# A change to a kernel

A Trainium2 kernel in Tile for eight cores. Each change is traced through the code before it is run; then its result is given, and at the end why.

## The inputs

From the reference program:

~~~python
D_MODEL = 1024
BATCH = 1
SEQ = 256
DEPTH = 2
POOL_WINDOWS = (2, 4, 8, 16)
POOL_GROUPS = len(POOL_WINDOWS)
POOL_GROUP_DIM = D_MODEL // POOL_GROUPS
POOL_WIDTH = POOL_GROUPS * POOL_GROUP_DIM
ATTN_GROUPS = ((128, 1), (512, 4), (2048, 16))
HEADS_PER_GROUP = 4
N_HEADS = HEADS_PER_GROUP * len(ATTN_GROUPS)
HEAD_DIM = D_MODEL // 8
ATTN_WIDTH = N_HEADS * HEAD_DIM
ATTN_OUT = HEADS_PER_GROUP * HEAD_DIM
Q_BLOCK = 64
NEG_INF = -1e30
N_BUCKETS = 32
MAX_DISTANCE = 1024
D_FF = ((8 * D_MODEL // 3 + 255) // 256) * 256
CONV_WIDTH = 3
EPS = 1e-6
SPLITS = [int(s) for s in np.cumsum([POOL_WIDTH, ATTN_WIDTH, ATTN_WIDTH, ATTN_WIDTH, D_MODEL])]
IN_WIDTH = POOL_WIDTH + 3 * ATTN_WIDTH + 2 * D_MODEL
kernel_name = "hybrid_pool_dilated_attn_convffn_encoder"
_drawn_inputs = setup_float32
def setup_float32(seed: int = 0) -> dict:
    key = jax.random.key(0)
    ks = jax.random.split(key, 16)
    f32 = jnp.float32
    def nrm(k, shape, scale):
        return jax.random.normal(k, shape, f32) * scale
    return {
        "x": nrm(ks[0], (BATCH, SEQ, D_MODEL), 1.0),
        "w_in": nrm(ks[1], (DEPTH, D_MODEL, IN_WIDTH), D_MODEL ** -0.5),
        "w_pool": nrm(ks[2], (DEPTH, POOL_GROUPS, POOL_GROUP_DIM, POOL_GROUP_DIM), POOL_GROUP_DIM ** -0.5),
        "pool_scale": 1.0 + nrm(ks[3], (DEPTH, POOL_WIDTH), 0.02),
        "w_a": nrm(ks[4], (DEPTH, POOL_WIDTH, D_MODEL), POOL_WIDTH ** -0.5),
        "w_b": nrm(ks[5], (DEPTH, ATTN_OUT, D_MODEL), ATTN_OUT ** -0.5),
        "w_o": nrm(ks[6], (DEPTH, D_MODEL, D_MODEL), D_MODEL ** -0.5),
        "norm1": 1.0 + nrm(ks[7], (DEPTH, D_MODEL), 0.02),
        "norm2": 1.0 + nrm(ks[8], (DEPTH, D_MODEL), 0.02),
        "w_up": nrm(ks[9], (DEPTH, D_MODEL, 2 * D_FF), D_MODEL ** -0.5),
        "conv_w": nrm(ks[10], (DEPTH, CONV_WIDTH, D_FF), CONV_WIDTH ** -0.5),
        "conv_b": nrm(ks[11], (DEPTH, D_FF), 0.01),
        "w_down": nrm(ks[12], (DEPTH, D_FF, D_MODEL), D_FF ** -0.5),
        "rel_bias": nrm(ks[13], (N_BUCKETS, N_HEADS), 0.2),
        "norm_f": 1.0 + nrm(ks[14], (D_MODEL,), 0.02),
    }
def setup_float32(seed=0):
    import zlib
    import numpy as np
    out = dict(_drawn_inputs(seed))
    spreads = {}
    factors = {'pool_scale': 4.464,
     'norm1': 3.899,
     'norm2': 2.82,
     'conv_b': 8.0,
     'rel_bias': 3.55,
     'norm_f': 2.887}
    for name, (base, spread) in spreads.items():
        noise = np.random.default_rng([zlib.crc32(name.encode()), seed]).standard_normal(out[name].shape)
        drawn = base * np.exp(spread * noise) if base else spread * noise
        out[name] = __import__('jax').numpy.asarray(drawn.astype(out[name].dtype))
    for name, factor in factors.items():
        out[name] = (out[name] * factor).astype(out[name].dtype)
    return out
def setup_inputs():
    return {k: jnp.asarray(v).astype(jnp.bfloat16) for k, v in setup_float32(0).items()}
~~~

## The kernel

This version passes the check below. Lines that stand in the diff are not repeated here, as marked.

~~~python
import numpy as np
import ml_dtypes
import concourse.bass as bass
from concourse import mybir
from concourse import replica_groups as rg
A = mybir.ActivationFunctionType
OP = mybir.AluOpType
AX = mybir.AxisListType
BF = mybir.dt.bfloat16
F32 = mybir.dt.float32
GROUPS = [list(range(8))]
P = 128
S = 256
D = 1024
DFF = 2816
FC = DFF // 8
FT = [(0, 128), (128, 128), (256, 96)]
NEG = -1.0e30
EPS = 1e-6
ALL8 = ("core_a", "core_b", "hbm")
WINDOWS = (2, 4, 8, 16)
def input_shard_spec():
    return {
        "w_pool": (None, ("core_a", "core_b"), None, "hbm"),
        "pool_scale": (None, ALL8),
        "w_a": (None, None, ALL8),
        "w_b": (None, None, ALL8),
        "w_o": (None, ALL8, None),
        "w_down": (None, ALL8, None),
        "conv_w": (None, None, ALL8),
        "conv_b": (None, ALL8),
    }
def _buckets(rel):
    n = -rel
    half = 16
    ret = (n < 0).astype(np.int32) * half
    n = np.abs(n)
    max_exact = 8
    large = max_exact + (np.log(np.maximum(n, 1) / max_exact)
                         / np.log(1024 / max_exact) * (half - max_exact)).astype(np.int32)
    large = np.minimum(large, half - 1)
    return (ret + np.where(n < max_exact, n, large)).astype(np.int32)
def _onehot():
    out = np.zeros((2, 33, 4, 256), np.float32)
    x = np.arange(255) - 127
    for p in range(2):
        ds = [2 * x - p, 2 * x + 1 - p, 2 * x, 2 * x]
        ok = [np.abs(ds[0]) <= 64, np.abs(ds[1]) <= 64, ds[2] % 4 == 0, ds[3] % 16 == 0]
        for b in range(4):
            bk = np.where(ok[b], _buckets(ds[b]), 32)
            out[p, bk, b, np.arange(255)] = 1.0
            out[p, 32, b, 255] = 1.0
    return out.astype(ml_dtypes.bfloat16)
def _pool_mats():
    perm = np.concatenate([np.arange(0, S, 2), np.arange(1, S, 2)])
    out = np.zeros((4, S, S), np.float32)
    i = np.arange(S)
    for g, w in enumerate(WINDOWS):
        lo = np.clip(i - w // 2, 0, S)
        hi = np.clip(i - w // 2 + w, 0, S)
        t = np.zeros((S, S), np.float32)
        for r in range(S):
            t[lo[r]:hi[r], r] = 1.0 / (hi[r] - lo[r])
            t[r, r] -= 1.0
        out[g] = t[perm][:, perm]
    return out.astype(ml_dtypes.bfloat16)
def kernel(tc, ins, outs):
# ... lines 68 to 75 stand in the diff
        tc.sbuf_pool(name="wt", bufs=1) as wp,
        tc.sbuf_pool(name="sb", bufs=1) as sb,
        tc.sbuf_pool(name="tmp", bufs=2) as tmp,
        tc.sbuf_pool(name="xb", bufs=2) as xb,
        tc.psum_pool(name="ps", bufs=8) as pp,
        tc.tile_pool(name="dr", bufs=1, space=bass.MemoryType.DRAM) as drp,
    ):
        def ps(dt=F32, n=512):
            return pp.tile([P, n], dt, name="ps", tag="ps")
        gates = {}
        def gate_on(ins, key):
            if key and key in gates:
# ... lines 88 to 113 stand in the diff
        WI = [wp.tile([P, 8, 8 * P], BF, name=f"wi{l}", tag=f"wi{l}") for l in range(2)]
        CT0, CT1, CT2, CW, CV0, CGP, CGA = [i * P for i in (0, 1, 2, 3, 5, 6, 7)]
        WPO = [wp.tile([P, 2, P], BF, name=f"wpo{l}") for l in range(2)]
        WA = [wp.tile([P, 8, P], BF, name=f"wa{l}") for l in range(2)]
        WB = [wp.tile([P, 4, P], BF, name=f"wb{l}") for l in range(2)]
        WO = [wp.tile([P, D], BF, name=f"wo{l}") for l in range(2)]
        WU = [wp.tile([P, 8, 2, FC], BF, name=f"wu{l}") for l in range(2)]
        WD = [wp.tile([P, 3, D], BF, name=f"wd{l}") for l in range(2)]
        tmat = wp.tile([P, 2, S], BF, name="tmat")
        chain = []
        def load(out_, in_, gate=None):
            ins_ = nc.sync.dma_start(out=out_, in_=in_)
            if gate:
                gate_on(ins_, gate)
            if len(chain) >= 3:
                tc.add_manual_dep(ins_.ins, chain[-3], mybir.DependencyInfo(mybir.DependencyClass.Sync, mybir.DependencyReason.DATA), reason="three loads in flight")
            chain.append(ins_.ins.name)
# ... lines 131 to 139 stand in the diff
        def load_mid(l, gate=None):
            load(WA[l][:], ins["w_a"][l].rearrange("(k p) f -> p k f", p=P), gate)
            load(WB[l][:], ins["w_b"][l].rearrange("(k p) f -> p k f", p=P), gate)
            load(WO[l][:], ins["w_o"][l], gate)
        def load_up(l, j, gate=None):
            load(WU[l][:, :, j, :], ins["w_up"][l].rearrange("(k p) f -> p k f", p=P)[:, :, bass.ds(spid * FC + j * DFF, FC)], gate)
        def load_down(l, gate=None):
            for i, (o, n) in enumerate(FT):
                load(WD[l][0:n, i, :], ins["w_down"][l, o:o + n, :], gate)
        def window_mid0():
            load_up(0, 1, "mid0")
        def window_up0():
            load_down(0, "up0")
            load_in(1, 0, 4, "up0")
        def window_in1():
            load_in(1, 4, 8, "in1")
            load_pool(1, "in1")
            load_mid(1, "in1")
        def window_up1():
            load_up(1, 1, "up1")
            load_down(1, "up1")
        hooks = {
            "mid0": window_mid0,
            "up0": window_up0,
            "in1": window_in1,
            "mid1": lambda: load_up(1, 0, "mid1"),
            "up1": window_up1,
        }
        def on_gate(key, ins):
# ... lines 169 to 183 stand in the diff
        nc.sync.dma_start(out=cwt[0:6, :], in_=ins["conv_w"][:, :, :].rearrange("l w f -> (l w) f"))
        nc.sync.dma_start(out=cwt[6:8, :], in_=ins["conv_b"][:, :])
        load(xo[:], ins["x"][0].rearrange("(a i two) d -> two a i d", two=2, a=4)[bass.ds(nc.sync.snap(spid // 4), 1), bass.ds(nc.sync.snap(spid % 4), 1), :, :].rearrange("o q i d -> (o q i) d"))
        load_mid(0)
        load_up(0, 0)
        ones = wp.tile([P, P], BF, name="ones")
        nc.vector.memset(ones[:], 1.0)
        one32 = wp.tile([P, 1], F32, name="one32")
        nc.vector.memset(one32[:], 1.0)
        eps = wp.tile([P, 1], F32, name="eps")
        nc.vector.memset(eps[:], EPS)
        scr = wp.tile([P, 1], F32, name="scr")
        def preload(func, after=None):
# ... lines 197 to 211 stand in the diff
        hank = wp.tile([P, 4, P], BF, name="hank")
        base = tvd[:]
        hsrc = bass.AP(tensor=base.tensor, offset=base.offset, ap=[[1, P], [256, 4], [1, P]])
        nc.gpsimd.dma_start(out=hank[:], in_=hsrc)
        cw = wp.tile([P, 3, 8], F32, name="cw")
        h0 = sb.tile([P, 256], F32, name="h0")
        cd = [wp.tile([P, 3, 3, P], BF, name=f"cd{l}") for l in range(2)]
        def conv_diags(l):
            for i, (o, n) in enumerate(FT):
# ... lines 221 to 225 stand in the diff
                nc.tensor.transpose(pt[0:n, i * 8:(i + 1) * 8], cwt[:, o:o + n], ident[0:8, 0:8])
                nc.vector.tensor_copy(cw[0:n, i, :], pt[0:n, i * 8:(i + 1) * 8])
            pt = ps(BF, 1024)
            for k in range(8):
                nc.tensor.transpose(pt[:, k * 32:(k + 1) * 32], xo[:, k * P:(k + 1) * P], ident[0:32, 0:32])
            nc.vector.tensor_copy(h0[:], pt[:, 0:256])
        xg0 = sb.tile([P, 2, 8, P], BF, name="xg0")
        diag = sb.tile([P, 2, P], F32, name="diag")
        onesf = sb.tile([P, P], F32, name="onesf")
        nc.vector.memset(onesf[:], 1.0)
        ssq = sb.tile([P, 2], F32, name="ssq")
        junk = sb.tile([P, 2, D], BF, name="junk")
        rsc0 = sb.tile([P, 2], F32, name="rsc0")
        rs0 = sb.tile([P, 256], F32, name="rs0")
        preload(A.Sqrt)
# ... lines 241 to 247 stand in the diff
        nc.scalar.activation(rsc0[:], ssq[:], A.Sqrt, scale=1.0 / D, bias=eps[:])
# ... lines 249 to 281 stand in the diff
            sps = ps()
            for i in range(NP):
# ... lines 284 to 297 stand in the diff
            r_ = tmp.tile([P, 32], F32, name="r_")
            rq = tmp.tile([P, 32], F32, name="rq")
            nc.scalar.activation(rq[:], sps[:, 0:32], A.Sqrt, scale=1.0 / D, bias=eps[:])
            nc.vector.reciprocal(r_[:], rq[:])
# ... lines 302 to 309 stand in the diff
            parts = []
            for hb in range(NP):
                part = xb.tile([P, 8, MB, 32], BF, name=f"part{tag}{hb}", tag=f"part{hb}")
                for i in range(MB):
                    if given:
                        pt = given(hb * MB + i)
                    else:
                        pt = ps()[:, 0:256]
                        mms(pt, hb * MB + i)
                    dst = part[:, :, i, :]
                    src = pt.rearrange("p (s t) -> p s t", t=32)
                    if i % 2 == 0:
                        nc.vector.tensor_copy(dst, src)
                    else:
                        nc.scalar.copy(dst, src)
                parts.append(part)
            return parts
        def mixer(l, xc, full, rs, h):
            wi = WI[l]
            par = lambda k: xc[:, bass.ds(tp1, 1), k, :].rearrange("p o t -> p (o t)")
            def proj_T(dst_ps, col):
                for k in range(8):
                    nc.tensor.matmul(dst_ps, wi[:, k, col:col + P], full(k), start=(k == 0), stop=(k == 7))
            comb = tmp.tile([P, 2, 3, 256], BF, name="comb")
# ... lines 334 to 340 stand in the diff
                        mine = t[:, arm.logical % 2]
                        cc.remote_dma(mine, mine, remote_sem=cc.sems[i], pid=pe.peer_pid, routing_id=pe.peer_routing_id, dma_engine_mask=pe.peer_dma_mask)
                    cc.wait_inc(cc.sems[i], 16, acquire=[t[:]])
                qk_scale = float(P) ** -0.25
                pa, pb = ps(), ps()
                proj_T(pa[:, 0:256], CT0)
                if l == 0:
                    spread_rs0()
                proj_T(pa[:, 256:512], CT1)
                proj_T(pb[:, 0:256], CT2)
                t2 = lambda e: comb[:, bass.ds(e, 1), 2, :].rearrange("p o t -> p (o t)")
                for i_ in range(2):
                    nc.vector.scalar_tensor_tensor(comb[:, bass.ds(vp, 1), i_, :].rearrange("p o t -> p (o t)"), pa[:, i_ * 256:(i_ + 1) * 256], qk_scale, rs, OP.mult, OP.mult)
                nc.vector.scalar_tensor_tensor(t2(vp), pb[:, 0:256], qk_scale, rs, OP.mult, OP.mult)
                if l:
                    rsc = tmp.tile([P, 2], F32, name="rsc")
                    prs = ps()
                    for j in range(2):
                        nc.tensor.matmul(prs[:, j:j + 1], rs[0:1, j * P:(j + 1) * P], one32[0:1, :], start=True, stop=True)
                    nc.vector.tensor_copy(rsc[:], prs[:, 0:2])
                else:
                    rsc = rsc0
                rscp = tmp.tile([P, 1], F32, name="rscp")
                nc.vector.tensor_copy(rscp[:], rsc[:, bass.ds(vp, 1)])
                to_peer(comb, 0)
                pu, pv = ps(), ps()
                for j in range(2):
                    for k in range(8):
                        nc.tensor.matmul(pu[:, j * 256:(j + 1) * 256], xc[:, j, k, :], wi[:, k, CW:CW + 256], start=(k == 0), stop=(k == 7))
                for k in range(8):
                    nc.tensor.matmul(pv[:, 0:P], par(k), wi[:, k, CV0:CV0 + P], start=(k == 0), stop=(k == 7))
                for j in range(2):
                    nc.scalar.activation(uvv[:, bass.ds(ap_, 1), 2 * j:2 * j + 2, :].rearrange("p o a t -> p (o a t)"), pu[:, j * 256:(j + 1) * 256],
                                         A.Copy, scale=rsc[:, j:j + 1])
                nc.vector.tensor_scalar(uvv[:, bass.ds(vp, 1), 4, :].rearrange("p o t -> p (o t)"), pv[:, 0:P],
                                        rscp[:], None, OP.mult)
# ... lines 377 to 383 stand in the diff
                nmx = tmp.tile([P, 1], F32, name="nmx")
                nc.vector.reduce_max(nmx[:], lg[:], axis=AX.X, negate=True)
                pr = tmp.tile([P, 512], BF, name="pr")
                ssum = tmp.tile([P, 1], F32, name="ssum")
                nc.scalar.activation(pr[:], lg[:], A.Exp, bias=nmx[:], accum_out=ssum[:])
# ... lines 389 to 395 stand in the diff
                    proj_T(pg[:, 0:256], c)
                    gin = tmp.tile([P, 256], BF, name="tgf")
                    nc.vector.tensor_tensor(gin[:], pg[:, 0:256], rs, OP.mult)
                    nc.scalar.activation(tg[:, i, :], gin[:], A.Tanh, scale=0.5)
                if l:
                    gate(0, CGP)
                pl = tmp.tile([P, 2, 256], BF, name="pl")
                pp_ = ps()
                for ct in range(2):
                    for j in range(2):
                        nc.tensor.matmul(pp_[:, ct * 256:(ct + 1) * 256], uvv[:, 0, 2 * j + ct, :], tmat[:, j, :], start=(j == 0), stop=(j == 1))
                nc.scalar.copy(pl[:], pp_[:].rearrange("p (c t) -> p c t", c=2))
                po2 = ps()
                for ct in range(2):
                    nc.tensor.matmul(po2[:, 0:256], WPO[l][:, ct, :], pl[:, ct, :], start=(ct == 0), stop=(ct == 1))
                pot = tmp.tile([P, 256], BF, name="pot")
                nc.scalar.activation(pot[:], po2[:, 0:256], A.Copy, scale=gv[:, 40 + l:41 + l])
                inc = cc.remote_dma_broadcast_einops(ag_p[:], pot[:], remote_sem=cc.sems[2], repeat="R p f -> S p R f")
                cc.wait_inc(cc.sems[2], inc, acquire=[ag_p[:]])
                pt = ps()
                for b in range(4):
                    nc.tensor.matmul(pt[:, b * P:(b + 1) * P], pr[:, b * P:(b + 1) * P], dg[:], start=True, stop=True)
                pT = tmp.tile([P, 4, P], BF, name="pT")
                nc.vector.tensor_copy(pT[:], pt[:].rearrange("p (b t) -> p b t", b=4))
                po = ps()
                vop = [uvv[:, 0, 4, :], uvv[:, 1, 4, :]] + [
                    uvv[:, 1, 0:4, :].rearrange("p (j c) t -> p j c t", j=2)[:, bass.ds(tp1, 1), c, :].rearrange("p o t -> p (o t)") for c in range(2)]
                for b in range(4):
                    nc.tensor.matmul(po[:, 0:P], vop[b], pT[:, b, :], start=(b == 0), stop=(b == 3))
                at = tmp.tile([P, P], BF, name="at")
                nc.vector.tensor_copy(at[:], po[:, 0:P])
                inc = cc.remote_dma_broadcast_einops(ag_a[:], at[:], remote_sem=cc.sems[3], repeat="R p f -> S p R f")
                cc.wait_inc(cc.sems[3], inc, acquire=[ag_a[:]])
                if not l:
                    gate(0, CGP)
                    late_setup()
# ... lines 432 to 453 stand in the diff
                o, n = FT[i]
                for k in ks:
                    mm = nc.tensor.matmul(dst[0:n, 0:256], WU[l][:, k, j, o:o + n], full(k), start=(k == 0), stop=(k == 7))
                    if k == 0 and i == 0 and j == 0:
                        on_gate(f"up{l}", mm)
            def conv(i):
                o, n = FT[i]
                asb = tmp.tile([P, 258], BF, name="asb")
                nc.gpsimd.memset(asb[:, 0:1], 0.0)
                nc.gpsimd.memset(asb[:, 257:258], 0.0)
                nc.vector.tensor_tensor(asb[0:n, P + 1:257], pa[i][0:n, 0:P], rs[0:n, 0:P], OP.mult)
                nc.vector.tensor_tensor(asb[0:n, 1:P + 1], pa[i][0:n, P:256], rs[0:n, P:256], OP.mult)
                pc = ps()
                for tap in (0, 2, 1):
                    if tap == 1:
                        nc.tensor.matmul(pc[0:n, 0:P], cd[l][0:n, i, 1, 0:n], asb[0:n, P + 1:257], start=False, stop=False)
                        nc.tensor.matmul(pc[0:n, P:256], cd[l][0:n, i, 1, 0:n], asb[0:n, 1:P + 1], start=False, stop=True)
                    else:
                        src = asb[0:n, tap // 2:tap // 2 + 257]
                        src = bass.AP(tensor=src.tensor, offset=src.offset, ap=[list(src.ap[0]), [P + 1, 2], [1, P]])
                        nc.tensor.matmul(pc[0:n, 0:256], cd[l][0:n, i, tap, 0:n], src, start=(tap == 0), stop=False)
                ge = tmp.tile([P, 256], BF, name="ge", bufs=3)
                nc.scalar.activation(ge[0:n, :], pc[0:n, 0:256], A.Gelu_apprx_tanh, bias=cw[0:n, i, 6 + l:7 + l])
                ges[i] = ge
            def gate(i):
                o, n = FT[i]
                pgr = tmp.tile([P, 256], BF, name="pgr")
                nc.vector.tensor_tensor(pgr[0:n, :], pg[i][0:n, 0:256], rs[0:n, :], OP.mult)
# ... lines 482 to 510 stand in the diff
        for i in range(NP):
            for j in range(2):
                src = xr[i][:, 4 * j:4 * j + 4, :].rearrange("p r (m t) -> p m r t", t=32)
                dst = xc[:, j, MB * i:MB * i + MB, :].rearrange("p m (r t) -> p m r t", t=32)
                cp = nc.vector.tensor_copy(dst, src)
                if i == NP - 1 and j == 0:
                    on_gate("in1", cp)
        h, full, xr, rs = mixer(1, xc, full, rs, h)
        xs, r_ = ffn(1, full, rs, h)
        xn = sb.tile([P, 8, 32], BF, name="xn")
# ... lines 521 to 527 stand in the diff
        fin = wp.tile([P, 8, 8 * P], BF, name="fin", tag="wi0")[0:32]
        with tc.collective(replica_groups=GROUPS, shared_outs=[fin], sems=1) as cc:
            inc = cc.remote_dma_broadcast_einops(fin, on[:], remote_sem=cc.sems[0], repeat="R p f -> S p R f")
            cc.wait_inc(cc.sems[0], inc, acquire=[fin])
        ov = out[0].rearrange("(a i two) d -> two a i d", two=2, a=4)
        for two in range(2):
            eng = nc.sync if two == 0 else nc.scalar
            eng.dma_start(out=ov[two].rearrange("a i d -> i a d"), in_=fin[:, 4 * two:4 * two + 4, :])
~~~

## The check

Each version is built for the chip and then run in the instruction-level simulator with its race detector on. The run must end, and the outputs must be finite and agree with the reference within bounds. A version can fail by a data race, a semaphore race, a deadlock, NaN or inf, wrong values, a read of memory that it has not written, or a refusal by the build. The simulator fills memory that was never written with NaN and refuses most reads of bytes that still belong to an earlier tile. Tile gives a tile its slot at its first write; tiles of one tag take their slots in the order in which the code first writes them, while other ready work may be reordered; a deadlock over slots is found when the kernel is built.

## Change 1, to the kernel above

~~~diff
--- before.py
+++ after.py
@@ -68,8 +68,7 @@
     nc = tc.nc
     out = outs[0]
     ident_np = np.eye(P, dtype=np.float32).astype(ml_dtypes.bfloat16)
-    c_id = nc.inline_tensor(ident_np, name="c_id")
-    c_anti = nc.inline_tensor(np.ascontiguousarray(ident_np[::-1]), name="c_anti")
+    c_id = nc.inline_tensor(np.concatenate([ident_np, ident_np[::-1]], axis=1), name="c_id")
     c_hot = nc.inline_tensor(_onehot(), name="c_hot")
     c_pool = nc.inline_tensor(_pool_mats(), name="c_pool")
     with (
@@ -88,26 +87,24 @@
                 tc.add_manual_dep(ins.ins, gates[key], mybir.DependencyInfo(mybir.DependencyClass.Sync, mybir.DependencyReason.DATA), reason="load window")
             return ins
         xf = sb.tile([P, 2, D], BF, name="xf")
-        ident = wp.tile([P, P], BF, name="ident")
-        anti = wp.tile([P, P], BF, name="anti")
+        idt = wp.tile([P, 2 * P], BF, name="idt")
+        ident, anti = idt[:, 0:P], idt[:, P:2 * P]
         for j in range(2):
             nc.scalar.dma_start(out=xf[64 * j:64 * j + 64], in_=ins["x"][0].rearrange("(q i two) d -> q i two d", two=2, q=2)[j])
-        nc.scalar.dma_start(out=ident[:], in_=c_id[:, :])
+        nc.scalar.dma_start(out=idt[:], in_=c_id[:, :])
         spid = nc.sync.partition_id()
         sh = nc.sync.snap(spid // 2)
         sp = nc.sync.snap(spid % 2)
-        shp = nc.sync.snap(sh * sp)
-        cw0 = nc.s_assert_within(nc.sync.snap(sh * 256 - shp * P + sp * 4608), 0, 7552)
-        cw1 = nc.s_assert_within(nc.sync.snap(sh * 256 - shp * P + sp * 4992 + P), 0, 7552)
         vp = nc.vector.snap(nc.vector.partition_id() % 2)
         apid = nc.scalar.partition_id()
         ap_ = nc.scalar.snap(apid % 2)
-        ah = nc.scalar.snap(apid // 2)
         tpid = nc.tensor.partition_id()
+        th = nc.tensor.snap(tpid // 2)
         tp1 = nc.tensor.snap(tpid % 2)
-        rb = wp.tile([33, 3], BF, name="rb")
-        hot = wp.tile([33, 4, 256], BF, name="hot")
-        sm = sb.tile([42, P], BF, name="sm")
+        rb = wp.tile([33, 12], BF, name="rb")
+        hot = wp.tile([33, 2, 1024], BF, name="hot")
+        sm2 = sb.tile([26, P], BF, name="sm2")
+        sm = sb.tile([16, P], BF, name="sm")
         cwt = sb.tile([8, FC], BF, name="cwt")
         xo = sb.tile([32, D], BF, name="xo")
         nc.vector.memset(rb[:], NEG)
@@ -131,9 +128,9 @@
         def load_win(l, cols, off, gate=None):
             load(WI[l][:, :, cols:cols + P], ins["w_in"][l].rearrange("(k p) f -> p k f", p=P)[:, :, bass.ds(off, P)], gate)
         def load_in(l, lo, hi, gate=None):
-            for c, off in ((CT0, sh * P + sp * 1024 + 1024), (CT1, sh * P + sp * 512 + 2560), (CT2, sh * P + sp * 2048 + 1536),
-                           (CW, cw0), (CW + P, cw1),
-                           (CV0, sh * P + 4096), (CGP, spid * P + 5632), (CGA, spid * P + 6656))[lo:hi]:
+            for c, off in [f() for f in (lambda: (CT0, sh * P + sp * 1024 + 1024), lambda: (CT1, sh * P + sp * 512 + 2560), lambda: (CT2, sh * P + sp * 2048 + 1536),
+                           lambda: (CW, cwo[0]), lambda: (CW + P, cwo[1]),
+                           lambda: (CV0, sh * P + 4096), lambda: (CGP, spid * P + 5632), lambda: (CGA, spid * P + 6656))[lo:hi]]:
                 load_win(l, c, off, gate)
         def load_pool(l, gate=None):
             load(WPO[l][:], ins["w_pool"][l, 0].rearrange("(j p) d -> p j d", p=P), gate)
@@ -169,15 +166,16 @@
             gates[key] = ins.ins.name
             if key in hooks:
                 hooks[key]()
-        for i, nm in enumerate(("norm1", "norm2")):
-            nc.scalar.dma_start(out=sm[16 * i:16 * i + 16, :], in_=ins[nm][:, :].rearrange("l (k p) -> (l k) p", p=P))
-        nc.scalar.dma_start(out=sm[32:40, :], in_=ins["norm_f"][:].rearrange("(k p) -> k p", p=P))
-        nc.scalar.dma_start(out=sm[40:42, :], in_=ins["pool_scale"][:, :])
-        nc.scalar.dma_start(out=hot[:], in_=c_hot[:, :, :, :].rearrange("a k b x -> k a b x")[:, bass.ds(ap_, 1), :, :].rearrange("k a b x -> k (a b) x"))
-        for g in range(3):
-            nc.scalar.dma_start(out=rb[0:32, g:g + 1], in_=ins["rel_bias"][:, bass.ds(ah + 4 * g, 1)])
-        load_in(0, 0, 6)
-        load(anti[:], c_anti[:, :])
+        nc.scalar.dma_start(out=sm[0:16, :], in_=ins["norm1"][:, :].rearrange("l (k p) -> (l k) p", p=P))
+        nc.gpsimd.dma_start(out=rb[0:32, :], in_=ins["rel_bias"][:, :])
+        nc.gpsimd.dma_start(out=hot[:], in_=c_hot[:, :, :, :].rearrange("a k b x -> k a (b x)"))
+        nc.gpsimd.dma_start(out=sm2[0:16, :], in_=ins["norm2"][:, :].rearrange("l (k p) -> (l k) p", p=P))
+        nc.gpsimd.dma_start(out=sm2[16:24, :], in_=ins["norm_f"][:].rearrange("(k p) -> k p", p=P))
+        nc.gpsimd.dma_start(out=sm2[24:26, :], in_=ins["pool_scale"][:, :])
+        load_in(0, 0, 3)
+        shp = nc.sync.snap(sh * sp)
+        cwo = [nc.s_assert_within(nc.sync.snap(o), 0, 7552) for o in (sh * 256 - shp * P + sp * 4608, sh * 256 - shp * P + sp * 4992 + P)]
+        load_in(0, 3, 6)
         load_pool(0)
         load(tmat[:], c_pool[:, :, :].rearrange("g (j p) t -> p g j t", p=P)[:, bass.ds(sh, 1), :, :].rearrange("p g j t -> p (g j) t"))
         load_in(0, 6, 8)
@@ -197,15 +195,15 @@
             nc.scalar.activation(scr[0:1, :], eps[0:1, :] if after is None else after, func, scale=0.0)
         gv = wp.tile([P, 42], F32, name="gv")
         pt = ps(BF, 1024)
-        nc.tensor.transpose(pt[:, 0:42], sm[:], ident[0:42, 0:42])
-        nc.vector.tensor_copy(gv[:], pt[:, 0:42])
+        nc.tensor.transpose(pt[:, 0:16], sm[0:16, :], ident[0:16, 0:16])
+        nc.vector.tensor_copy(gv[:, 0:16], pt[:, 0:16])
         tv = sb.tile([1, 4, 256], BF, name="tv")
         for b2 in range(2):
             pt = ps()
             for b in range(2):
                 blk = b2 * 2 + b
                 g = max(0, blk - 1)
-                nc.tensor.matmul(pt[0:1, b * 256:(b + 1) * 256], rb[:, g:g + 1], hot[:, blk, :], start=True, stop=True)
+                nc.tensor.matmul(pt[0:1, b * 256:(b + 1) * 256], rb[:, bass.ds(th + 4 * g, 1)], hot[:, bass.ds(tp1, 1), blk * 256:blk * 256 + 256].rearrange("k o x -> k (o x)"), start=True, stop=True)
             nc.vector.tensor_copy(tv[:, 2 * b2:2 * b2 + 2, :], pt[0:1, :].rearrange("o (b x) -> o b x", b=2))
         tvd = drp.tile([1, 1024], BF, name="tvd")
         nc.gpsimd.dma_start(out=tvd[:], in_=tv[:].rearrange("o b x -> o (b x)"))
@@ -220,6 +218,10 @@
             for i, (o, n) in enumerate(FT):
                 for q in range(3):
                     nc.vector.tensor_scalar(cd[l][0:n, i, q, :], ident[0:n, :], cw[0:n, i, 3 * l + q:3 * l + q + 1], None, OP.mult)
+        def late_gains():
+            pt = ps(BF, 1024)
+            nc.tensor.transpose(pt[:, 0:26], sm2[:], ident[0:26, 0:26])
+            nc.vector.tensor_copy(gv[:, 16:42], pt[:, 0:26])
         def late_setup():
             pt = ps(BF, 1024)
             for i, (o, n) in enumerate(FT):
@@ -241,7 +243,7 @@
         for k in range(8):
             pt = ps(BF, 1024)
             for j in range(2):
-                nc.tensor.transpose(pt[:, j * P:(j + 1) * P], xf[:, j, k * P:(k + 1) * P], ident[:])
+                nc.tensor.transpose(pt[:, j * P:(j + 1) * P], xf[:, j, k * P:(k + 1) * P], ident)
             nc.vector.tensor_scalar(xg0[:, :, k, :], pt[:, 0:256].rearrange("p (j t) -> p j t", j=2), gv[:, k:k + 1], None, OP.mult)
         for j in range(2):
             nc.scalar.activation(junk[:, j, :], xf[:, j, :], A.Square, accum_out=ssq[:, j:j + 1])
@@ -249,33 +251,27 @@
         preload(A.Exp, rsc0[0:1, 0:1])
         nc.vector.reciprocal(rsc0[:], rsc0[:])
         for j in range(2):
-            nc.vector.tensor_scalar(diag[:, j, :], ident[:], rsc0[:, j:j + 1], None, OP.mult)
+            nc.vector.tensor_scalar(diag[:, j, :], ident, rsc0[:, j:j + 1], None, OP.mult)
         def spread_rs0():
             pt = ps()
             for j in range(2):
                 nc.tensor.matmul(pt[:, j * P:(j + 1) * P], onesf[:], diag[:, j, :], start=True, stop=True)
             nc.vector.tensor_copy(rs0[:], pt[:, 0:256])
-        def exchange(name, pieces, kind, pat):
-            dsts = [xb.tile(shape, dt, name=f"{name}{i}", tag=f"{name[:2]}{i}") for i, (shape, dt, _) in enumerate(pieces)]
-            with tc.collective(replica_groups=GROUPS, shared_outs=[d[:] for d in dsts], sems=len(pieces)) as cc:
-                for i, (_, _, fn) in enumerate(pieces):
-                    inc = cc.remote_dma_broadcast_einops(dsts[i][:], fn(), remote_sem=cc.sems[i], **{kind: pat})
-                    cc.wait_inc(cc.sems[i], inc, acquire=[dsts[i][:]])
-            return dsts
-        NP = 4
+        NP = 2
         MB = 8 // NP
-        def residual_norm(tag, parts, h, scale, gi, key, nxt, final=False):
+        def landings(tag):
+            W = 8 // NP * 32
+            rcs = [xb.tile([P, 8, W], BF, name=f"rc{tag}{i}", tag=f"rc{i}") for i in range(NP)]
+            xr = [xb.tile([P, 8, W], BF, name=f"xr{tag}{i}", tag=f"xr{i}") for i in range(NP)]
+            xr.append(xb.tile([P, 8, 32], F32, name=f"xr{tag}r", tag="xrr"))
+            return rcs, xr
+        def send(cc, i, dst, src, kind, pat):
+            inc = cc.remote_dma_broadcast_einops(dst[:], src, remote_sem=cc.sems[i], **{kind: pat})
+            cc.wait_inc(cc.sems[i], inc, acquire=[dst[:]])
+        def residual_norm(cc, s0, rcs, xr, tag, parts, h, scale, gi, key, nxt, final=False):
             W = MB * 32
-            gb = lambda i: gv[:, gi * 8 + MB * i:gi * 8 + MB * i + MB].unsqueeze(2).broadcast_to([P, MB, 32])
-            v3 = lambda ap: ap.rearrange("p (m t) -> p m t", t=32)
-            hg = tmp.tile([P, 256], F32, name="hg")
             for i in range(NP):
-                sl = slice(i * W, (i + 1) * W)
-                nc.gpsimd.tensor_tensor(v3(hg[:, sl]), v3(h[:, sl]), gb(i), OP.mult)
-            gs = tmp.tile([P, 8], F32, name="gs")
-            nc.gpsimd.tensor_scalar(gs[:], gv[:, gi * 8:gi * 8 + 8], scale, None, OP.mult)
-            rcs = exchange(f"rc{tag}", [([P, 8, W], BF, (lambda i=i: parts[i][:].rearrange("p s m t -> p s (m t)"))) for i in range(NP)],
-                           "rearrange", "R p S f -> S p R f")
+                send(cc, s0 + i, rcs[i], parts[i][:].rearrange("p s m t -> p s (m t)"), "rearrange", "R p S f -> S p R f")
             hn = sb.tile([P, 256], F32, name=f"h{tag}")
             sq = tmp.tile([P, 256], BF, name="sq")
             xs = tmp.tile([P, NP, W], F32 if final else BF, name=f"xs{int(final)}")
@@ -284,14 +280,14 @@
                 sl = slice(i * W, (i + 1) * W)
                 acc = ps()
                 for r in range(8):
-                    mm = nc.tensor.matmul(acc[:, 0:W], ident[:], rcs[i][:, r, :], start=(r == 0), stop=(r == 7))
+                    mm = nc.tensor.matmul(acc[:, 0:W], ident, rcs[i][:, r, :], start=(r == 0), stop=(r == 7))
                     if i == 0 and r == 0:
                         on_gate(key, mm)
-                for m in range(MB):
-                    c = slice(m * 32, m * 32 + 32)
-                    q = i * MB + m
-                    nc.vector.scalar_tensor_tensor(xs[:, i, c], acc[:, c], gs[:, q:q + 1], hg[:, q * 32:q * 32 + 32], OP.mult, OP.add)
                 nc.vector.scalar_tensor_tensor(hn[:, sl], acc[:, 0:W], scale, h[:, sl], OP.mult, OP.add)
+                nc.vector.tensor_tensor(xs[:, i, :].rearrange("p (m t) -> p m t", t=32), hn[:, sl].rearrange("p (m t) -> p m t", t=32),
+                                        gv[:, gi * 8 + MB * i:gi * 8 + MB * i + MB].unsqueeze(2).broadcast_to([P, MB, 32]), OP.mult)
+                if not final:
+                    send(cc, s0 + NP + i, xr[i], xs[:, i, :], "repeat", "R p f -> S p R f")
                 nc.scalar.activation(sq[:, sl], hn[:, sl], A.Square)
             for m in range(8):
                 nc.tensor.matmul(sps[:, 0:32], ones[:], sq[:, m * 32:(m + 1) * 32], start=(m == 0), stop=(m == 7))
@@ -302,8 +298,7 @@
             if final:
                 return xs, r_
             preload(nxt, rq[0:1, 0:1])
-            pc = [([P, 8, W], BF, (lambda i=i: xs[:, i, :])) for i in range(NP)] + [([P, 8, 32], F32, lambda: r_[:])]
-            xr = exchange(f"xr{tag}", pc, "repeat", "R p f -> S p R f")
+            send(cc, s0 + 2 * NP, xr[NP], r_[:], "repeat", "R p f -> S p R f")
             full = lambda k: xr[k // MB][:].rearrange("p r (m t) -> p r m t", t=32)[:, :, k % MB, :]
             return hn, full, xr, xr[NP][:].rearrange("p r t -> p (r t)")
         def partial_out(tag, mms, given=None):
@@ -334,7 +329,8 @@
             uvv = tmp.tile([P, 2, 5, P], BF, name="uvv")
             ag_a = xb.tile([P, 8, P], BF, name=f"aga{l}", tag="aga")
             ag_p = xb.tile([P, 8, 256], BF, name=f"agp{l}", tag="agp")
-            with tc.collective(replica_groups=GROUPS, shared_outs=[comb[:], uvv[:], ag_a[:], ag_p[:]], sems=4) as cc:
+            rcs, xr = landings(f"m{l}")
+            with tc.collective(replica_groups=GROUPS, shared_outs=[t[:] for t in (comb, uvv, ag_a, ag_p, *rcs, *xr)], sems=5 + 2 * NP) as cc:
                 def to_peer(t, i):
                     for arm in tc.SwitchCoreId([mybir.EngineType.Pool], n=128):
                         pe = rg.get_hbm_peer(arm.pa)
@@ -375,9 +371,11 @@
                 nc.vector.tensor_scalar(uvv[:, bass.ds(vp, 1), 4, :].rearrange("p o t -> p (o t)"), pv[:, 0:P],
                                         rscp[:], None, OP.mult)
                 to_peer(uvv, 1)
+                if not l:
+                    late_gains()
                 lg = ps()
                 qs = lambda src, kind: comb[:, src, kind, :].rearrange("p (j t) -> p j t", j=2)[:, bass.ds(tp1, 1), :].rearrange("p o t -> p (o t)")
-                nc.tensor.matmul(lg[:], anti[:], hank[:].rearrange("p b x -> p (b x)"), start=True, stop=False)
+                nc.tensor.matmul(lg[:], anti, hank[:].rearrange("p b x -> p (b x)"), start=True, stop=False)
                 nc.tensor.matmul(lg[:, 0:256], qs(0, 0), comb[:, 0, 1, :], start=False, stop=False)
                 nc.tensor.matmul(lg[:, 256:384], qs(0, 2), qs(1, 1), start=False, stop=False)
                 nc.tensor.matmul(lg[:, 384:512], qs(1, 0), qs(1, 2), start=False, stop=True)
@@ -389,7 +387,7 @@
                 rsum = tmp.tile([P, 1], F32, name="rsum")
                 nc.vector.reciprocal(rsum[:], ssum[:])
                 dg = tmp.tile([P, P], BF, name="dg")
-                nc.vector.tensor_scalar(dg[:], ident[:], rsum[:], None, OP.mult)
+                nc.vector.tensor_scalar(dg[:], ident, rsum[:], None, OP.mult)
                 tg = tmp.tile([P, 2, 256], BF, name="tg")
                 def gate(i, c):
                     pg = ps()
@@ -432,22 +430,22 @@
                 gate(1, CGA)
                 preload(A.Sqrt, tg[0:1, 1, 0:1])
                 conv_diags(l)
-            ya = ps()
-            for k in range(8):
-                mm = nc.tensor.matmul(ya[:, 0:256], WA[l][:, k, :], ag_p[:, k, :], start=(k == 0), stop=(k == 7))
-                if k == 0:
-                    on_gate(f"mid{l}", mm)
-            t1 = tmp.tile([P, 256], BF, name="t1")
-            nc.vector.scalar_tensor_tensor(t1[:], tg[:, 0, :], 1.0, ya[:, 0:256], OP.add, OP.mult)
-            yb = ps()
-            for hh in range(4):
-                nc.tensor.matmul(yb[:, 0:256], WB[l][:, hh, :], ag_a[:, 2 * hh:2 * hh + 2, :].rearrange("p r t -> p (r t)"), start=(hh == 0), stop=(hh == 3))
-            t2 = tmp.tile([P, 256], BF, name="t2")
-            nc.vector.scalar_tensor_tensor(t2[:], tg[:, 1, :], 1.0, yb[:, 0:256], OP.add, OP.mult)
-            mg = tmp.tile([P, 256], BF, name="mg")
-            nc.vector.tensor_tensor(mg[:], t1[:], t2[:], OP.add)
-            parts = partial_out(f"m{l}", lambda dst, m: nc.tensor.matmul(dst, WO[l][:, m * P:(m + 1) * P], mg[:], start=True, stop=True))
-            return residual_norm(f"m{l}", parts, h, 0.5, 2 + l, f"rsm{l}", A.Gelu_apprx_tanh)
+                ya = ps()
+                for k in range(8):
+                    mm = nc.tensor.matmul(ya[:, 0:256], WA[l][:, k, :], ag_p[:, k, :], start=(k == 0), stop=(k == 7))
+                    if k == 0:
+                        on_gate(f"mid{l}", mm)
+                t1 = tmp.tile([P, 256], BF, name="t1")
+                nc.vector.scalar_tensor_tensor(t1[:], tg[:, 0, :], 1.0, ya[:, 0:256], OP.add, OP.mult)
+                yb = ps()
+                for hh in range(4):
+                    nc.tensor.matmul(yb[:, 0:256], WB[l][:, hh, :], ag_a[:, 2 * hh:2 * hh + 2, :].rearrange("p r t -> p (r t)"), start=(hh == 0), stop=(hh == 3))
+                t2 = tmp.tile([P, 256], BF, name="t2")
+                nc.vector.scalar_tensor_tensor(t2[:], tg[:, 1, :], 1.0, yb[:, 0:256], OP.add, OP.mult)
+                mg = tmp.tile([P, 256], BF, name="mg")
+                nc.vector.tensor_tensor(mg[:], t1[:], t2[:], OP.add)
+                parts = partial_out(f"m{l}", lambda dst, m: nc.tensor.matmul(dst, WO[l][:, m * P:(m + 1) * P], mg[:], start=True, stop=True))
+                return residual_norm(cc, 4, rcs, xr, f"m{l}", parts, h, 0.5, 2 + l, f"rsm{l}", A.Gelu_apprx_tanh)
         def ffn(l, full, rs, h):
             pa, pg, acts, ges, pgr = {}, {}, {}, {}, {}
             def up(dst, i, j, ks):
@@ -482,29 +480,31 @@
                 ac = sb.tile([P, 256], BF, name=f"ac{l}{i}")
                 nc.vector.tensor_tensor(ac[0:n, :], ges[i][0:n, :], pgr[0:n, :], OP.mult)
                 acts[i] = ac
-            for i in range(3):
-                pa[i], pg[i] = ps(), ps()
-            for kk in range(0, 8, MB):
+            rcs, xr = landings(f"f{l}")
+            with tc.collective(replica_groups=GROUPS, shared_outs=[t[:] for t in (*rcs, *([] if l else xr))], sems=1 + 2 * NP) as cc:
                 for i in range(3):
-                    up(pa[i], i, 0, range(kk, kk + MB))
-            conv(0)
-            up(pg[0], 0, 1, range(8))
-            conv(1)
-            gate(0)
-            up(pg[1], 1, 1, range(8))
-            conv(2)
-            gate(1)
-            up(pg[2], 2, 1, range(8))
-            gate(2)
-            preload(A.Sqrt, ges[2][0:1, 0:1])
-            pd = [ps() for _ in range(4)]
-            dn = lambda m: pd[m // 2][:, (m % 2) * 256:(m % 2) * 256 + 256]
-            for i in range(3):
-                o, n = FT[i]
-                for m in range(8):
-                    nc.tensor.matmul(dn(m), WD[l][0:n, i, m * P:(m + 1) * P], acts[i][0:n, :], start=(i == 0 and m % 2 == 0), stop=(i == 2 and m % 2 == 1))
-            parts = partial_out(f"f{l}", None, dn)
-            return residual_norm(f"f{l}", parts, h, 1.0, (1 if l == 0 else 4), f"rsf{l}", A.Exp, final=(l == 1))
+                    pa[i], pg[i] = ps(), ps()
+                for kk in range(0, 8, MB):
+                    for i in range(3):
+                        up(pa[i], i, 0, range(kk, kk + MB))
+                conv(0)
+                up(pg[0], 0, 1, range(8))
+                conv(1)
+                gate(0)
+                up(pg[1], 1, 1, range(8))
+                conv(2)
+                gate(1)
+                up(pg[2], 2, 1, range(8))
+                gate(2)
+                preload(A.Sqrt, ges[2][0:1, 0:1])
+                pd = [ps() for _ in range(4)]
+                dn = lambda m: pd[m // 2][:, (m % 2) * 256:(m % 2) * 256 + 256]
+                for i in range(3):
+                    o, n = FT[i]
+                    for m in range(8):
+                        nc.tensor.matmul(dn(m), WD[l][0:n, i, m * P:(m + 1) * P], acts[i][0:n, :], start=(i == 0 and m % 2 == 0), stop=(i == 2 and m % 2 == 1))
+                parts = partial_out(f"f{l}", None, dn)
+                return residual_norm(cc, 0, rcs, xr, f"f{l}", parts, h, 1.0, (1 if l == 0 else 4), f"rsf{l}", A.Exp, final=(l == 1))
         h, full, xr, rs = mixer(0, xg0, lambda k: xg0[:, :, k, :], rs0[:], h0)
         h, full, xr, rs = ffn(0, full, rs, h)
         xc = sb.tile([P, 2, 8, P], BF, name="xc")
@@ -521,7 +521,7 @@
         nc.vector.tensor_tensor(xn[:], xs[:].rearrange("p i (m t) -> p (i m) t", t=32), r_[:].unsqueeze(1).broadcast_to([P, 8, 32]), OP.mult)
         po = ps(BF, 1024)
         for m in range(8):
-            nc.tensor.transpose(po[0:32, m * P:(m + 1) * P], xn[:, m, :], ident[:])
+            nc.tensor.transpose(po[0:32, m * P:(m + 1) * P], xn[:, m, :], ident)
         on = sb.tile([32, D], BF, name="on")
         nc.vector.tensor_copy(on[:, 0:512], po[0:32, 0:512])
         nc.scalar.copy(on[:, 512:1024], po[0:32, 512:1024])
~~~

### Trace

1. Hunks in order:
 - `c_id` becomes [128,256] holding identity beside its flip; `idt` [P,2P] with views `ident`, `anti`.
 - `ah` goes and `th` comes; `shp`, `cw0`, `cw1` move later as `cwo`.
 - `rb` is [33,12], `hot` [33,2,1024]; `sm` splits into `sm` (16 rows) and `sm2` (26 rows). Some loads move to the gpsimd queue.
 - `load_in` uses lambdas and is called 0:3, 3:6, 6:8.
 - `gv` is filled in two parts; `late_gains` is added.
 - The bias matmul takes dynamic slices on TensorE.
 - `exchange` is replaced by `landings` and `send`; NP goes 4 to 2; `hg` and `gs` go.
 - The mixer and ffn bodies enter one collective each, with 5+2·NP=9 and 1+2·NP=5 semaphores.

2. Identity. The concatenation on axis 1 puts the identity in columns 0–127 and `ident_np[::-1]` in 128–255, and one scalar DMA fills all 256. `ident, anti = idt[:, 0:P], idt[:, P:2 * P]` match. Both names are now access patterns, so `ident[0:n, :]` and `ident[0:8, 0:8]` slice a slice. Every whole-tile use was rewritten to `ident` or `anti`. Closed.

3. Are `cwo` and `shp` read before they exist? `load_in(0, 0, 3)` slices the lambda tuple before calling, so only CT0, CT1 and CT2 run, which use `sh` and `sp`. `cwo` is assigned next, then `load_in(0, 3, 6)` calls the lambdas for CW, CW+P and CV0. Offsets at sh=3, sp=1: 768−384+4608=4992 and 768−384+4992+128=5504, inside 7552, as before. The windowed `load_in(1, ...)` calls come later. Closed by lambda evaluation order.

4. Bias table. Old column g held `rel_bias[:, ah + 4g]`. Now all twelve columns are held and the stationary operand is `rb[:, bass.ds(th + 4 * g, 1)]`; th is 0..3 and g is 0..2, so the last index is 11. Row 32 keeps NEG from the memset, which comes before the DMA in program order on overlapping bytes, so Tile orders them. `hot` is loaded as `k a (b x)`; the slice at tp1, columns blk·256 to +256, is the old `hot[:, blk, :]` for parity tp1, which equals pid%2 as `ap_` did. For blk=3, columns 768–1023. Stationary [33,1] and moving [33,256] give [1,256] in half a bank. A register offset on the stationary side has a two-byte aligned start for bf16. Values agree.

5. Gains. `sm` rows 0–15 are norm1 and go to `gv[:, 0:16]`. `sm2` rows 0–15 norm2, 16–23 norm_f, 24–25 pool_scale go to columns 16–41, thus 16–31, 32–39 and 40–41. Readers: xg0 uses columns 0–7; m0 has gi=2 (16–23), m1 gi=3 (24–31), f0 gi=1 (8–15), f1 gi=4 (32–39), pool scale 40+l. Does any reader of 16–41 come before `late_gains`? It is called after `to_peer(uvv, 1)` for l=0; the first such reader is `scale=gv[:, 40 + l:41 + l]` on `pot`, later in the code. The transpose takes 26 rows with a 26×26 identity and its even bf16 output run of 26 starts on a word, which the Trainium skill's PSUM page says keeps each element at its own address. Closed.

6. Residual arithmetic. Old: acc·(scale·g)+h·g. New: hn=acc·scale+h, then xs=hn·g. Equal apart from rounding. For NP=2, MB=4, W=128: i=0 takes hn columns 0–127 and gains gi·8..+3; i=1 columns 128–255 and gains +4..+7. The broadcast `tensor_tensor` has both inputs in SBUF at partition 0, legal on VectorE. In the final case xs is float32 and `xn` reads `p i (m t) -> p (i m) t`, 2·4=8 blocks. Closed.

7. NP=2 elsewhere. `partial_out` writes part[:, :, i, :] for i 0..3 with hb·4+i from 0 to 7. `full(k)` takes xr[k//4], block k%4. `up` runs kk=0 and 4, each with four k, so start at 0 and stop at 7 remain. The xc copy has source [P,4,4,32] and destination blocks 0–3 and then 4–7. The gate fires at i=1, j=0. Shapes agree.

8. Semaphore indices. Mixer: 0–3 as before; s0=4 gives rc at 4, 5, xr at 6, 7, r_ at 8; the count is 9. ffn: s0=0 gives rc 0, 1, xr 2, 3, r_ 4; the count is 5. Within one collective each index in use gets one send and one wait, so there no increment of one transfer can meet the wait of another. In f1 only 0 and 1 are used; three sit idle, with neither an increment nor a wait.

9. Removed collectives. The old `exchange` opened a fresh collective per step, so a peer's landing tile was announced then. Now rcs and xr stand in `shared_outs` at the start of the phase. Can a remote write hit bytes still being read? Each tag has two slots: rc0 order is m0, f0, m1, f1, so m1 reuses m0's slot. rc m0 is last read by the acc matmuls of m0. xr m0 is read throughout ffn 0; f0's xr takes the other slot. m1's xr needs m0's slot, whose last readers (`up`, `conv` and `gate` multiplies by rs) are earlier in ffn 0 than the opening of m1. So every opening depends only on earlier work.

10. Could that opening deadlock, by an output waiting on work inside itself? m1 reads xr f0 inside, but claims m0's slots. f0 reads xr m0 inside, but claims fresh ones. f1 would have claimed f0's xr slots, but `*([] if l else xr)` leaves them out; those tiles are never written, so they take no slot. `ag`, `comb` and `uvv` have two slots and two uses. No cycle. All eight cores also issue sends and waits in one order: rc0, rc1, xr0, xr1, r_.

11. Send of xr0 while xs[:,1,:] is still to be written: disjoint slices of one tile. Each landing is acquired before its reader through `acquire=[dst[:]]`. rc1 is sent before the acc loop. No nesting arises, since the returns lie inside the `with` and `ffn` is called after the mixer's closes.

12. PSUM. `late_gains` adds one `ps` between `pv` and `lg`, read at once by a VectorE copy; eight slots turn over. The rest keeps its write order. SBUF: `hot` grows by 2 KiB per partition, `sm2` is small, `hg` and `gs` go; the weights and the other tiles of the `wt` pool add to roughly 85 KiB of about 208.

13. No fault has been followed to a failure. The riskiest new access is the remote write of m1's xr into m0's slot from a collective opened early; it is closed by the two slots of `xb` and by ffn 0's reads standing before m1's opening. What remains is the builder's treatment of idle semaphores and never-written tiles in f1, which the Trainium skill does not say. The forecast is a pass.

Verdict before the run: it passes the check (chance of passing: 83 in 100).

### Result

The version passed the check.

## Why change 1 passed

A near version read memory that it had not written, or went out of bounds:

~~~text
concourse.bass_interp.WorkerFailure: Worker process crashed during simulation: 3 (exit code 1), 4 (exit code 1), 5 (exit code 1), 6 (exit code 1)
Worker 3 raised RuntimeError: Attempt to read data for sbuf tensor gv_250 (id: 33) accessed memory that's uninitialized
(The other workers' errors are in this exception's `raised`, and on stderr.)
~~~

From that version to this one:

~~~diff
--- before.py
+++ after.py
@@ -219,8 +219,9 @@
                 for q in range(3):
                     nc.vector.tensor_scalar(cd[l][0:n, i, q, :], ident[0:n, :], cw[0:n, i, 3 * l + q:3 * l + q + 1], None, OP.mult)
-        def late_setup():
+        def late_gains():
             pt = ps(BF, 1024)
             nc.tensor.transpose(pt[:, 0:26], sm2[:], ident[0:26, 0:26])
             nc.vector.tensor_copy(gv[:, 16:42], pt[:, 0:26])
+        def late_setup():
             pt = ps(BF, 1024)
             for i, (o, n) in enumerate(FT):
@@ -371,4 +372,6 @@
                                         rscp[:], None, OP.mult)
                 to_peer(uvv, 1)
+                if not l:
+                    late_gains()
                 lg = ps()
                 qs = lambda src, kind: comb[:, src, kind, :].rearrange("p (j t) -> p j t", j=2)[:, bass.ds(tp1, 1), :].rearrange("p o t -> p (o t)")
~~~

The change splits the 42-row `sm` in two, so `gv` is filled in two parts: columns 0–15 early, columns 16–41 from `sm2`. The easiest place to break is a reader of columns 16–41 that the code issues before that second write.

The first such reader is `nc.scalar.activation(pot[:], po2[:, 0:256], A.Copy, scale=gv[:, 40 + l:41 + l])`. For l=0 it comes before `late_setup()`, which is called only after both gathers are announced. The passing version puts the second copy, `nc.vector.tensor_copy(gv[:, 16:42], pt[:, 0:26])`, in `late_gains()` and calls it right after `to_peer(uvv, 1)`, ahead of `pot`. Tile then sees write before read and orders them.

The near version kept the three lines of `late_gains` at the head of `late_setup`. Column 40 was then read with nothing earlier in program order writing it, and its message names that tile: `gv_250` "accessed memory that's uninitialized". The message does not name the reader, but in the printed code the `pot` activation is the only reader of columns 16–41 that stands ahead of the `late_setup()` call. The rule comes from the code's order and the message: Tile cannot make a read wait for a write that the code issues later.

On a chip. No chip run of this version is shown, and a pass in the simulator leaves that open.

The trace in hindsight. The forecast was right. Step 5 decided it: it named `pot`'s `scale=gv[:, 40 + l:41 + l]` as the first reader of columns 16–41 and found `late_gains` ahead of it; the near version fails exactly there. Step 13 ranked a different access, the remote write into m1's `xr`, as riskiest, whereas the near run failed on the gains. Its doubt about f1's idle semaphores and unwritten `xr` is settled for build and simulator by the pass. Step 12's "roughly 85 KiB" has no shown sum; the weight tiles printed in the kernel come to 32 KiB for WI, 22 KiB for WU and 12 KiB for WD, 66 KiB before the smaller ones, so it is plausible and not decisive.

To carry over. When one load-and-copy that fills a tile is split into an early and a late part, list each reader of the late columns in code order and check that the late write is called before the first of them.
